# A change to a kernel

A Trainium2 kernel in Tile. Each change is traced through the code before it is run; then its result is given, and at the end why.

## The inputs

From the reference program:

~~~python
D_MODEL = 1024
BATCH = 1
SEQ = 512
DEPTH = 1
CHUNK = 64
BAND_PREV = 8
BAND = (BAND_PREV + 1) * CHUNK
REL_CLIP = 256
N_REL = REL_CLIP + CHUNK
W_A = D_MODEL // 2
HEAD_A = 64
H_A = W_A // HEAD_A
W_B = D_MODEL // 2
HEAD_B = 64
H_B = W_B // HEAD_B
DECAY_LORA = 64
A_LORA = 64
GATE_LORA = 128
D_FF = 4 * D_MODEL
ATT_COLS = 3 * W_A
RWKV_COLS = 3 * W_B + DECAY_LORA + A_LORA + GATE_LORA
GATE_COLS = 2 * D_MODEL
IN_COLS = ATT_COLS + RWKV_COLS + GATE_COLS
RMS_EPS = 1e-6
GN_EPS = HEAD_B * 1e-5
NEG_INF = -1e30
DEPTH_2 = 2
N_EVEN = (DEPTH_2 + 1) // 2
N_ODD = DEPTH_2 // 2
MIX_WIDTH = D_MODEL
HALF = MIX_WIDTH // 2
ML_HEADS = 4
ML_HD = HALF // ML_HEADS
ML_CHUNK = 64
FOX_HEADS = 8
FOX_HD = HALF // FOX_HEADS
FOX_QBLOCK = 128
SSM_HEADDIM = 64
SSM_HEADS = HALF // SSM_HEADDIM
SSM_GROUPS = 2
SSM_HPG = SSM_HEADS // SSM_GROUPS
SSM_STATE = 128
SSM_CONV = 4
SSM_CHUNK = 128
SSM_CONV_CH = HALF + 2 * SSM_GROUPS * SSM_STATE
POOL_WINDOWS = (2, 4, 8, 16)
FFN_CONV = 3
def setup_inputs(seed=0):
    out = dict(first_inputs(seed))
    for name, value in second_inputs(seed + 1).items():
        if name != "x":
            out[name + "_2"] = value
    return out
def setup_inputs(seed=0):
    import zlib
    import numpy as np
    out = dict(_drawn_inputs(seed))
    spreads = {}
    factors = {'ev_ml_norm_2': 8.0,
     'od_conv_b_2': 8.0,
     'od_d_skip_2': 8.0,
     'od_ssm_norm_2': 8.0,
     'od_pool_b_2': 8.0,
     'od_pool_scale_2': 2.824,
     'ffn_conv_b_2': 6.562}
    for name, (base, spread) in spreads.items():
        noise = np.random.default_rng([zlib.crc32(name.encode()), seed]).standard_normal(out[name].shape)
        drawn = base * np.exp(spread * noise) if base else spread * noise
        out[name] = __import__('jax').numpy.asarray(drawn.astype(out[name].dtype))
    for name, factor in factors.items():
        out[name] = (out[name] * factor).astype(out[name].dtype)
    return out
~~~

## The kernel

This version passes the check below. Parts that the changes do not touch are left out, as marked.

~~~python
import math
from contextlib import ExitStack
import numpy as np
import concourse.bass as bass
import concourse.tile as tile
from concourse import mybir
F32 = mybir.dt.float32
F32R = mybir.dt.float32r
BF16 = mybir.dt.bfloat16
AF = mybir.ActivationFunctionType
ALU = mybir.AluOpType
PSUM = bass.MemoryType.PSUM
D = 1024
S = 512
NT = 4
KD = 8
FF1 = 4096
FF2 = 2816
# ... lines 19 to 25 stand in the diff
    ("ln_x_w", 4), ("ln_x_b", 4),
    ("b_mq", 4), ("b_mk", 4), ("b_fq", 4), ("b_fk", 4), ("b_gate", 1),
    ("od_cw", 32), ("od_cb", 8), ("pool_b", 4), ("pool_s", 4), ("dt_bias", 1), ("a_log", 1),
    ("fcw0", 132), ("fcb0", 44), ("fcw1", 132), ("fcb1", 44),
]
COL, NPAR = {}, 0
for _n, _k in _COLS:
    COL[_n] = NPAR
    NPAR += _k
_ROWS = [
    ("post_mix_g", 1024), ("pre_ffn_g", 1024), ("post_ffn_g", 1024),
    ("ln1_g0", 1024), ("ln1_b0", 1024), ("ln2_g0", 1024), ("ln2_b0", 1024),
    ("ln1_g1", 1024), ("ln1_b1", 1024), ("ln2_g1", 1024), ("ln2_b1", 1024),
    ("b_mv", 512), ("b_mo", 512), ("b_fv", 512), ("ml_norm", 512), ("ssm_norm", 512), ("d_skip", 512),
]
ROW, NROW = {}, 0
for _n, _k in _ROWS:
    ROW[_n] = NROW
    NROW += _k
_CST = [
    ("bones", 128), ("gmask", 128), ("lmask", 128),
    ("reset", 512), ("rcnt", 64),
]
CST, NCST = {}, 0
for _n, _k in _CST:
    CST[_n] = NCST
    NCST += _k
def _constants():
    c = np.zeros((128, NCST), np.float32)
    def put(n, a):
        c[: a.shape[0], CST[n] : CST[n] + a.shape[1]] = a
    i = np.arange(128)
    put("bones", (i[:, None] // 64 == i[None, :] // 64) * 1.0)
    s, t = np.arange(64)[:, None], np.arange(64)[None, :]
    half = np.concatenate([(s < t) * 1.0, (s <= t) * 1.0], 1)
    put("gmask", np.concatenate([half, half], 0))
    lm = []
    for k in (16, 32):
        m = ((s // (2 * k) == t // (2 * k)) & ((s // k) % 2 == 1) & ((t // k) % 2 == 0)) * 1.0
        lm.append(np.concatenate([m, m], 0))
    put("lmask", np.concatenate(lm, 1))
    r = np.ones((128, 512))
    r[:, ::64] = 0.0
    put("reset", r)
    rc = np.zeros((128, 64))
    for g, w in enumerate((2, 4, 8, 16)):
        rc[:, g * 16 : g * 16 + 16] = 1.0 / np.minimum(np.arange(16) + 1, w)
    put("rcnt", rc)
    sel = np.zeros((32, 8, 128), np.float32)
    for h in range(8):
        sel[h, h, :] = 1.0
    return c, sel, np.eye(128, dtype=np.float32)
class Builder:
    def __init__(self, tc, A, dbg=None):
        self.tc, self.nc, self.A = tc, tc.nc, A
        self.dbg = dbg or {}
        self.n = 0
        self.first = {}
    def nm(self, s):
        self.n += 1
        return f"{s}_{self.n}"
    def pool(self, es, name, bufs=1, psum=False, side=None):
        kw = {"space": PSUM} if psum else {}
        if side:
            kw["side"] = side
        return es.enter_context(self.tc.tile_pool(name=name, bufs=bufs, reuse_waits="tile", **kw))
    def wchunk(self, src, a, b, keep=None):
        nc = self.nc
        n = a * b
        raw = self.wp.tile([128, 1024], F32, tag="raw", bufs=2, name=self.nm("raw"))[:, 0:n]
        nc.sync.dma_start(raw.rearrange("p (a b) -> p a b", a=a), src)
        pool, bufs = keep or (self.wp, 2)
        hi = pool.tile([128, 1024], F32R, tag="whi", bufs=bufs, name=self.nm("whi"))[:, 0:n]
        lo = pool.tile([128, 1024], F32R, tag="wlo", bufs=bufs, name=self.nm("wlo"))[:, 0:n]
        nc.scalar.activation(hi, raw, AF.Copy)
        nc.vector.tensor_tensor(lo, raw, hi.bitcast(F32), op=ALU.subtract)
# ... lines 102 to 108 left out
    def dense_A(self, xk, w, col0, pp, tag="mm", nf=2, half=None, ps=None, chunks=None):
        nc = self.nc
        K = len(xk)
        kc = 8 // nf
        if ps is None:
            ps = [pp.tile([128, 512], F32, tag=tag, name=self.nm("psA")) for _ in range(nf)]
        cs = slice(0, 512) if half is None else slice(half * 256, half * 256 + 256)
        for k0 in range(0, K, kc):
            hi, lo = chunks[k0 // kc] if chunks else self.chunk_A(w, col0, nf, k0)
            for f in range(nf):
                fs = slice(f * 128, f * 128 + 128)
                for a, wt in ((0, hi), (1, hi), (0, lo)):
                    for k in range(kc):
                        first = k0 == 0 and k == 0 and a == 0 and wt is hi
                        i = nc.tensor.matmul(
                            ps[f][:, cs], wt[:, k, fs], xk[k0 + k][a][:, cs],
                            start=first and half != 1,
                            stop=(k0 + kc >= K and k == kc - 1 and wt is lo), skip_group_check=half is not None,
                        )
                        if first and half == 0:
                            self.first[id(ps[f])] = i
                        elif first and half == 1:
                            self.order(self.first.pop(id(ps[f])), i)
        return ps
    def ahead(self, specs, pool, bufs=5):
        return [[self.chunk_A(w, c, nf, k0, (pool, bufs)) for k0 in range(0, KD, 8 // nf)] for w, c, nf in specs]
    def dense_A_start(self, xk, specs, pool=None, bufs=5, ch=None):
        ch = ch or self.ahead([(sp[0], sp[1], sp[4]) for sp in specs], pool, bufs)
        ps = [self.dense_A(xk, *sp, half=0, chunks=c) for sp, c in zip(specs, ch)]
        for p, sp, c in zip(ps, specs, ch):
            self.dense_A(xk, *sp, half=1, ps=p, chunks=c)
        return ps
    def dense_B(self, xk, w, col0, pp, tag="mm", width=512, toks=(0, 1, 2, 3), chunks=None):
# ... lines 142 to 146 left out
        else:
            two = [pp.tile([128, 512], F32, tag=tag, name=self.nm("psB")) for _ in range(2)]
# ... lines 149 to 165 left out
    def close_B(self, xk, w, pp, add, post, pool, rest=None, lag=1):
        a, b = rest or (0, len(xk))
        ps = self.dense_B(xk[a:b], w[a * 128 : b * 128, :], 0, pp)
# ... lines 169 to 171 left out
        ch = [self.chunk_B(w, 512, 512, 2 * k, (pool, 5)) for k in range(n)]
# ... lines 173 to 185 left out
    def split(self, src, hi, lo, lo_eng=None):
        nc = self.nc
        nc.scalar.activation(hi, src, AF.Copy)
        return (lo_eng or nc.vector).tensor_tensor(lo, src, hi.bitcast(F32), op=ALU.subtract)
    def xpair(self, pool, n, tag, bufs=1):
# ... lines 191 to 197 left out
    def to_T(self, xn, n, pair, t, pp, tag, k0=0):
        nc = self.nc
        hi, lo = pair
        for q in range(0, n, 4):
# ... lines 202 to 206 left out
            i = self.split(v, hi[:, k0 + q : k0 + q + m, t * 128 : t * 128 + 128], lo[:, k0 + q : k0 + q + m, t * 128 : t * 128 + 128])
# ... lines 208 to 215 left out
    def rsqrt(self, out, src, n, scale, eps):
        nc = self.nc
        nc.vector.tensor_scalar(out, src, scale, eps, op0=ALU.mult, op1=ALU.add)
# ... lines 219 to 251 left out
    def build(self, stop=None):
        tc, nc, A = self.tc, self.nc, self.A
        with ExitStack() as es:
# ... lines 255 to 265 left out
            with ExitStack() as es2:
                yp = self.pool(es2, "y1")
                self.ya = self.xpair(yp, 4, "ya")
# ... lines 269 to 278 left out
            self.layer0()
            if stop == "mix2":
                return self.finish()
            self.conv_ffn(0)
            if stop == "ffn2":
                return self.finish()
            self.layer1()
            if stop == "mix3":
                return self.finish()
            self.conv_ffn(1)
            self.xn_es.close()
    def finish(self):
        for t in range(4):
            self.nc.sync.dma_start(self.A["out"][t * 128 : t * 128 + 128, :], self.xN[:, t, :])
        self.xn_es.close()
    def block1_in(self, pool):
        nc, A = self.nc, self.A
        self.xT = hi, lo = self.xpair(self.xp, KD, "xT")
        with ExitStack() as es:
            ld = self.pool(es, "xload")
            pp = self.pool(es, "ps0", 1, psum=True)
            xs = [ld.tile([128, 1024], F32, name=self.nm("x")) for _ in range(4)]
            for t in range(4):
                nc.sync.dma_start(xs[t], A["x"][t * 128 : t * 128 + 128, :])
            ch = self.ahead([(A["w_in"], 3072, 2), (A["w_in"], 1536, 1)], pool, 3)
            junk = ld.tile([128, 1024], F32, name="junk")
            ps = [pp.tile([128, 512], F32, name=f"psT{k}") for k in range(8)]
            for t in range(4):
                r = self.stat(1)
                nc.scalar.activation(junk, xs[t], AF.Square, accum_out=r)
                i = self.rsqrt(r, r, 1, 1.0 / D, 1e-6)
                if t == 3:
                    for n in ("par", "cst"):
                        self.order(i, nc.gpsimd.dma_start(getattr(self, n), A[n]))
                nc.vector.tensor_scalar(xs[t], xs[t], r, None, op0=ALU.mult)
                for k in range(8):
                    nc.tensor.transpose(ps[k][:, t * 128 : t * 128 + 128], xs[t][:, k * 128 : k * 128 + 128], self.ident)
            for k in range(8):
                g = self.start[:, 128 + k : 129 + k]
                nc.scalar.activation(hi[:, k, :], ps[k], AF.Copy, scale=g)
                self.x_ready = nc.vector.scalar_tensor_tensor(lo[:, k, :], ps[k], g, hi[:, k, :].bitcast(F32), op0=ALU.mult, op1=ALU.subtract)
        return ch
    def block1_mix(self, es, stop, early_es, ch):
        nc, A = self.nc, self.A
        w_in = A["w_in"]
        xk = self.klist(self.xT)
        ps_es = ExitStack()
        mm = self.mm = self.pool(ps_es, "psmm", 2, psum=True)
        self.ax = self.pool(ps_es, "psax", 2, psum=True)
        self.ch = self.pool(ps_es, "psch", 1, psum=True)
        at_es = ExitStack()
        self.at = self.pool(at_es, "psat", 2, psum=True)
        self.po = self.pool(at_es, "pspo", 1, psum=True)
        self.nax = self.nch = 0
        rw_es = ExitStack()
        dp = self.pool(rw_es, "derived", side="right")
        rp = self.pool(rw_es, "rwkv", side="right")
        d = self.der = {}
        dr = rw_es.enter_context(self.tc.tile_pool(name="rwd", bufs=1, space=bass.MemoryType.DRAM))
        self.minv = [[dr.tile([4, 4, 2, 64, 64], F32, name=f"{n}{i}") for n in ("mD", "tD", "ttD")] for i in range(2)]
        def derive(name, src, n, s1, s2):
            d[name] = dp.tile([128, n], F32, name="d_" + name)
            self.order(self.x_ready, nc.vector.tensor_scalar(d[name], self.p(src, 0, n), s1, s2, op0=ALU.mult, op1=ALU.add))
        derive("omu", "shift_mu", 14, -1.0, 1.0)
        derive("w0h", "w0", 4, 0.5, 0.0)
        derive("a0h", "a0", 4, 0.5, 0.0)
        derive("kah", "k_a", 4, 0.5, 0.0)
        d["c1"] = dp.tile([128, 2], F32, name="d_c1")
        nc.vector.memset(d["c1"][:, 0:1], 8.0 * math.log(2.0))
# ... lines 348 to 368 stand in the diff
            for n in (1, 2):
                self.order(last, nc.gpsimd.dma_start(self.minv[i][n].rearrange("h c e s t -> (h c e s t)").rearrange("(p x) -> p x", p=128), z))
        self.after = None
        self.rwkv_half(0, xk, rp, early[1])
        with ExitStack() as es2:
            ap = self.pool(es2, "att")
            self.attention1(xk, ap)
        at_es.close()
        self.ax2 = self.pool(ps_es, "psax2", 2, psum=True)
        self.ch2 = self.pool(ps_es, "psch2", 1, psum=True)
        self.g_es = ExitStack()
        gp = self.pool(self.g_es, "gates")
        self.yb += [gp.tile([128, 512], F32, name=f"yb{i}") for i in (2, 3)]
        hb = gp.tile([128, 16], F32, name="hb")
        nc.vector.tensor_scalar(hb, self.p("gate_bias", 0, 16), 0.5, None, op0=ALU.mult)
        self.rwkv_half(1, xk, rp)
        self.gates = []
        def gate_pair(fp):
            for j in range(2):
# ... lines 388 to 403 stand in the diff
    def gate_mul(self, y, w, fp, gts):
        ps = self.dense_A(self.klist(y), self.A[w], fp * 256, self.mm)
        for f in range(2):
            self.nc.vector.tensor_tensor(gts[f], ps[f], gts[f], op=ALU.mult)
    def block1_out(self, es):
        nc, A = self.nc, self.A
        mm = self.mm
        xk = self.klist(self.xT)
        self.xn_es = ExitStack()
        self.xN = self.pool(self.xn_es, "xn", side="right").tile([128, 4, 1024], F32, name="xN")
        for t in range(4):
            nc.gpsimd.dma_start(self.xN[:, t, :], A["x"][t * 128 : t * 128 + 128, :])
        with ExitStack() as es2:
            mg = self.xpair(self.pool(es2, "mg", side="right"), 8, "mg")
            m_es = ExitStack()
            mp = self.pool(m_es, "merge")
            sb = self.xpair(mp, 4, "sb")
# ... lines 421 to 429 stand in the diff
                    nc.vector.tensor_tensor(gts[0][f], gts[0][f], gts[1][f], op=ALU.add)
                    self.split(gts[0][f], mg[0][:, fp * 2 + f, :], mg[1][:, fp * 2 + f, :])
            self.ps_es.close()
            m_es.close()
            self.g_es.close()
            np_ = self.pool(es2, "norm")
            g1 = self.brow(np_, "post_mix_g")
            g2 = self.brow(np_, "pre_ffn_g")
            pp = self.pool(es2, "psB", 8, psum=True)
            self.xT = self.xpair(self.xp, KD, "xT")
            u = np_.tile([128, 4, 1024], F32, name="u")
            ss = [self.sp.tile([128, 2], F32, name=self.nm("ss")) for _ in range(4)]
            junk = np_.tile([128, 1024], F32, name="junk")
            def add(t, j, ps):
                us = u[:, t, j * 512 : j * 512 + 512]
                nc.scalar.activation(us, ps, AF.Copy)
                self.sq_half(us, junk[:, j * 512 : j * 512 + 512], ss[t], j)
            def post(t):
                h2 = lambda a: [a[:, 0:512], a[:, 512:1024]]
                self.rms_apply(h2(u[:, t, :]), ss[t], g1, u[:, t, :])
                nc.vector.tensor_tensor(self.xN[:, t, :], self.xN[:, t, :], u[:, t, :], op=ALU.add)
                self.rms_n(h2(self.xN[:, t, :]), g2, u[:, t, :], junk)
                self.to_T(u[:, t, :], 8, self.xT, t, pp, "mm", 0)
            self.close_B(self.klist(mg), A["w_out"], pp, add, post, np_, lag=2)
    def block1_ffn(self):
        nc, A = self.nc, self.A
        xk = self.klist(self.xT)
        with ExitStack() as es:
            hp = self.pool(es, "hid")
            pp = self.pool(es, "psF", 8, psum=True)
            hid = self.xpair(hp, 12, "hid")
            rb = lambda: hp.tile([128, 512], F32, tag="r", bufs=2, name=self.nm("r"))
            with ExitStack() as es2:
                early = self.dense_A_start(xk, [(A["w_up"], fp * 256, pp, "mm", 2) for fp in range(3)], self.pool(es2, "early", side="right"), 6)
            up = self.pool(es, "u")
            g1 = self.brow(up, "post_ffn_g")
            u = up.tile([128, 4, 1024], F32, name="u")
            ss = [self.sp.tile([128, 2], F32, name=self.nm("ss")) for _ in range(4)]
            junk = up.tile([128, 1024], F32, name="junk")
            f0 = 0
            for stage, nf in enumerate((12, 12, 8)):
                if stage:
                    hid = self.xpair(hp, 12, "hid")
                for fp in range(nf // 2):
                    if f0 == 0 and fp < 3:
                        ps = early[fp]
                    else:
                        ps = self.dense_A(xk, A["w_up"], (f0 + fp * 2) * 128, pp)
                    for f in range(2):
                        k = fp * 2 + f
                        r = rb()
                        nc.scalar.activation(r, ps[f], AF.Relu)
                        nc.scalar.activation(hid[0][:, k, :], r, AF.Square)
                        nc.vector.tensor_tensor(r, r, r, op=ALU.mult)
                        nc.vector.tensor_tensor(hid[1][:, k, :], r, hid[0][:, k, :].bitcast(F32), op=ALU.subtract)
                w = A["w_down"][f0 * 128 : (f0 + nf) * 128, :]
                f0 += nf
                if stage < 2:
                    for j in range(2):
                        ps = self.dense_B(self.klist(hid, nf), w, j * 512, pp)
                        for t in range(4):
                            us = u[:, t, j * 512 : j * 512 + 512]
                            if stage == 0:
                                nc.scalar.activation(us, ps[t], AF.Copy)
                            else:
                                nc.vector.tensor_tensor(us, ps[t], us, op=ALU.add)
            self.xT = self.xpair(self.xp, KD, "xT")
            def add(t, j, ps):
                us = u[:, t, j * 512 : j * 512 + 512]
                nc.vector.tensor_tensor(us, ps, us, op=ALU.add)
                self.sq_half(us, junk[:, j * 512 : j * 512 + 512], ss[t], j)
            def post(t):
                self.rms_apply([u[:, t, 0:512], u[:, t, 512:1024]], ss[t], g1, u[:, t, :])
                nc.vector.tensor_tensor(self.xN[:, t, :], self.xN[:, t, :], u[:, t, :], op=ALU.add)
                self.to_T(self.xN[:, t, :], 8, self.xT, t, pp, "mm", 0)
            self.close_B(self.klist(hid, nf), w, pp, add, post, up)
    def close_ln(self, xk, w, gn, bn, np_, pp, last=False, rest=None):
        nc = self.nc
        g, b = self.brow(np_, gn), self.brow(np_, bn)
        if not last:
            self.xT = self.xpair(self.xp, KD, "xT")
        st = [self.sp.tile([128, 2, 6], F32, tag="bnst", bufs=8, name=self.nm("bnst")) for _ in range(4)]
# ... lines 512 to 518 left out
        def post(t):
            self.ln_apply(self.xN[:, t, :], st[t], g, b)
            if not last:
                self.to_T(self.xN[:, t, :], 8, self.xT, t, pp, "mm", 0)
# ... lines 523 to 525 left out
    def conv_ffn(self, l):
        nc, A = self.nc, self.A
        xk = self.klist(self.xT)
        up, dn = A[f"fup{l}"], A[f"fdn{l}"]
        with ExitStack() as es:
# ... lines 531 to 535 left out
            with ExitStack() as es2:
                early = self.dense_A_start(xk, [(up, c, pp, "mm", 2) for c in (0, FF2, 256)], self.pool(es2, "early"), 6)
            np_ = self.pool(es, "norm")
            for half, nf in enumerate((12, 10)):
                if half:
                    hid = self.xpair(hp, 12, "hid")
                for fp in range(nf // 2):
                    vs = []
                    for j in range(2):
                        if f0 == 0 and 2 * fp + j < 3:
                            ps = early[2 * fp + j]
                        else:
                            ps = self.dense_A(xk, up, j * FF2 + (f0 + fp * 2) * 128, pp)
                        for f in range(2):
                            ft = j * 22 + f0 + fp * 2 + f
                            v = vb()
                            nc.scalar.activation(v, ps[f], AF.Identity, scale=self.p(f"fcw{l}", 88 + ft), bias=self.p(f"fcb{l}", ft))
                            for tap, sh in ((1, 1), (0, 2)):
                                nc.vector.scalar_tensor_tensor(v[:, sh:], ps[f][:, : 512 - sh], self.p(f"fcw{l}", tap * 44 + ft), v[:, sh:], op0=ALU.mult, op1=ALU.add)
                            if j == 1:
                                nc.scalar.activation(v, v, AF.Silu)
                            vs.append(v)
                    for f in range(2):
                        k = fp * 2 + f
                        nc.vector.tensor_tensor(vs[f], vs[f], vs[2 + f], op=ALU.mult)
                        self.split(vs[f], hid[0][:, k, :], hid[1][:, k, :])
# ... lines 562 to 569 left out
                else:
                    self.close_ln(kl, w, f"ln2_g{l}", f"ln2_b{l}", np_, pp, last=(l == 1))
                f0 += nf
    def log1pexp_neg_abs(self, out, u):
        nc = self.nc
        nc.scalar.activation(out, u, AF.Abs)
        nc.scalar.activation(out, out, AF.Exp, scale=-1.0)
        nc.scalar.activation(out, out, AF.Ln, bias=1.0)
    def layer0(self):
        nc, A = self.nc, self.A
        xk = self.klist(self.xT)
        W = A["ev_w_in"]
        with ExitStack() as es:
            with ExitStack() as es2:
                lp = self.pool(es2, "l0")
                dr = es2.enter_context(self.tc.tile_pool(name="l0d", bufs=1, space=bass.MemoryType.DRAM))
                mm = self.mm = self.pool(es2, "psmm", 2, psum=True)
# ... lines 587 to 592 left out
                with ExitStack() as es3:
                    early = self.dense_A_start(xk, [(A["ev_wg"], 0, self.ax, "ax", 1), (W, 0, mm, "mm", 2), (W, 256, self.ax, "ax", 2)], self.pool(es3, "early"))
# ... lines 595 to 598 left out
                nc.scalar.activation(gu, ps, AF.Identity, bias=self.p("b_gate"))
# ... lines 600 to 615 left out
                nc.scalar.activation(em, em, AF.Exp, scale=-1.0)
# ... lines 617 to 628 left out
                def featT(col0, tag, half, scale, bias):
                    out = []
                    ps = early[1 + half] if col0 == 0 else self.dense_A(xk, W, col0 + half * 256, mm)
                    for f in range(2):
                        t = lp.tile([128, 512], F32, tag=tag, bufs=4, name=self.nm(tag))
                        ft = half * 2 + f
                        nc.scalar.activation(t, ps[f], AF.Identity, scale=scale, bias=bias(ft))
                        out.append(t)
# ... lines 637 to 640 left out
                mv = [lp.tile([128, 4, 132], F32, name=self.nm("mv")) for _ in range(4)]
                for t in range(4):
                    nc.gpsimd.memset(mv[t][:, :, 128:132], 1.0)
                for half in range(2):
                    ps = self.dense_B(xk, W, 1024 + half * 256, mm, width=256)
# ... lines 646 to 651 left out
                og = [lp.tile([128, 512], F32, name=self.nm("og")) for _ in range(4)]
                for half in range(2):
                    hs = slice(half * 256, half * 256 + 256)
                    ps = self.dense_B(xk, W, 1536 + half * 256, mm, width=256)
                    for t in range(4):
                        nc.vector.tensor_tensor(og[t][:, hs], ps[t], bo[:, hs], op=ALU.add)
                        nc.scalar.activation(og[t][:, hs], og[t][:, hs], AF.Tanh, scale=0.5)
# ... lines 659 to 672 left out
                for hf in range(2):
# ... lines 674 to 676 left out
                    ps = self.dense_B(xk, W, 3080 + hf * 256, mm, width=256)
                    for t in range(4):
                        nc.vector.tensor_tensor(fv[:, t, :], ps[t], bf[:, hf * 256 : hf * 256 + 256], op=ALU.add)
                    os_ = [lb.tile([128, 4, 128], F32, tag="o", bufs=2, name=self.nm("o")) for _ in range(2)]
# ... lines 681 to 683 left out
                    if hf == 1:
                        self.mix_part(self.klist(y)[0:6], A["ev_w_out"][0:768, :], mm)
# ... lines 686 to 692 left out
    def rows_to_T(self, o, hi, lo):
        nc = self.nc
        ps = self.at.tile([128, 512], F32, tag="ax", name=self.nm("psr"))
        for t in range(4):
            nc.tensor.transpose(ps[:, t * 128 : t * 128 + 128], o[:, t, :], self.ident)
        self.split(ps, hi, lo)
    def mlstm_head(self, h, lp, q, k, mv, og, M, sel, col, y):
# ... lines 700 to 702 left out
        po = [self.po.tile([128, 2, 132], F32, tag="po", name=self.nm("pho")) for _ in range(2)]
        for j in range(4):
# ... lines 705 to 708 left out
            if j < 3:
                nc.scalar.activation(w[:, 128:n], pM[:, 128 * j + 128 : 512], AF.Exp, bias=col[:, j, h : h + 1])
# ... lines 711 to 738 left out
    def layer1_z(self, xk, W, zs, half, mm):
        nc = self.nc
        hs = slice(half * 256, half * 256 + 256)
        ps = self.dense_B(xk, W, half * 256, mm, width=256)
        for t in range(4):
            nc.scalar.activation(zs[t][:, hs], ps[t], AF.Tanh, scale=0.5)
            nc.vector.scalar_tensor_tensor(zs[t][:, hs], zs[t][:, hs], 1.0, ps[t], op0=ALU.add, op1=ALU.mult)
    def layer1(self):
        nc, A = self.nc, self.A
        xk = self.klist(self.xT)
        W = A["od_w_in"]
        with ExitStack() as es:
            with ExitStack() as es2:
                lp = self.pool(es2, "l1")
                mm = self.mm = self.pool(es2, "psmm", 2, psum=True)
# ... lines 754 to 759 left out
                with ExitStack() as es3:
                    early = self.dense_A_start(xk, [(A["od_wg"], 0, ax, "ax", 1), (W, 1024, mm, "mm", 2), (W, 1280, ax, "ax", 2)], self.pool(es3, "early"))
# ... lines 762 to 765 left out
                nc.scalar.activation(dt, ps[0:32, :], AF.Identity, bias=self.p("dt_bias")[0:32])
# ... lines 767 to 782 left out
                for fp in (2, 3, 0, 1):
                    ps = early[fp - 1] if fp >= 2 else self.dense_A(xk, W, 512 + fp * 256, *((mm, "mm") if fp == 0 else (ax, "ax")))
                    for f in range(2):
                        ft = fp * 2 + f
                        v = lp.tile([128, 512], F32, name=self.nm("xbc"))
                        nc.scalar.activation(v, ps[f], AF.Identity, scale=self.p("od_cw", 24 + ft), bias=self.p("od_cb", ft))
                        for tap, sh in ((2, 1), (1, 2), (0, 3)):
                            nc.vector.scalar_tensor_tensor(v[:, sh:], ps[f][:, : 512 - sh], self.p("od_cw", tap * 8 + ft), v[:, sh:], op0=ALU.mult, op1=ALU.add)
                        nc.scalar.activation(v, v, AF.Silu)
                        xbc[ft] = v
                dsk = self.brow(lp, "d_skip", 512)
                xdt, xd = [], []
                for t in range(4):
# ... lines 796 to 803 left out
                    xdt.append(a)
                    xd.append(b)
# ... lines 806 to 808 left out
                def decay(h, j):
# ... lines 810 to 829 left out
                    if j < 3:
                        nc.scalar.activation(w[:, 128:n], pb[:, 128 * j + 128 : 512], AF.Exp, bias=nb)
# ... lines 832 to 851 left out
                zs = [lb.tile([128, 512], F32, name=self.nm("zs")) for _ in range(4)]
# ... lines 853 to 856 left out
                for fp in (1, 0):
                    ps = self.dense_A(xk, W, 1544 + fp * 256, mm)
                    for f in (1, 0):
                        g = fp * 2 + f
# ... lines 861 to 864 left out
                        for lv in range(g + 1):
                            sh = 1 << lv
                            s2 = lb.tile([128, 512], F32, tag="psum", bufs=3, name=self.nm("ps2"))
                            (nc.vector if g == 3 else nc.gpsimd).tensor_tensor(s2[:, sh:], s[:, sh:], s[:, : 512 - sh], op=ALU.add)
                            nc.scalar.activation(s2[:, 0:sh], s[:, 0:sh], AF.Copy)
# ... lines 870 to 876 left out
                        nc.scalar.activation(u, pg, AF.Identity, scale=self.p("pool_s", g), bias=pbs[:, g : g + 1])
                        self.split(u, y[0][:, 4 + g, :], y[1][:, 4 + g, :])
                    self.layer1_z(xk, W, zs, 1 - fp, mm)
                self.mix_part(self.klist(y)[4:8], A["od_w_out"][512:1024, :], mm)
                sn = self.brow(lb, "ssm_norm", 512)
                for t in range(4):
                    nc.vector.scalar_tensor_tensor(xd[t], xd[t], 0.5, zs[t], op0=ALU.mult, op1=ALU.mult)
                    ss = self.stat(1)
                    nc.scalar.activation(zs[t], xd[t], AF.Square, accum_out=ss)
                    self.rsqrt(ss, ss, 1, 1.0 / 512, 1e-5)
                    nc.vector.scalar_tensor_tensor(xd[t], xd[t], ss, sn, op0=ALU.mult, op1=ALU.mult)
                    self.to_T(xd[t], 4, y, t, ax, "ax", 0)
            with ExitStack() as es2:
                np_ = self.pool(es2, "norm")
                pp = self.pool(es2, "psB", 8, psum=True)
                self.close_ln(self.klist(y), A["od_w_out"], "ln1_g1", "ln1_b1", np_, pp, rest=(0, 4))
    def order(self, a, b):
        i = mybir.DependencyInfo(mybir.DependencyClass.NoSync, mybir.DependencyReason.SCHED_ONLY)
        self.tc.add_manual_dep(b.ins, a.ins.name, i, reason="order")
    def shift(self, ps, out, j):
        nc = self.nc
        nc.scalar.activation(out, ps, AF.Copy, scale=self.der["omu"][:, j : j + 1])
        nc.vector.scalar_tensor_tensor(
            out[:, 1:512], ps[:, 0:511], self.p("shift_mu", j), out[:, 1:512], op0=ALU.mult, op1=ALU.add)
    def axt(self, half, name):
        self.nax += 1
        pool = self.ax if half == 0 or self.nax % 2 else self.ax2
        return pool.tile([128, 512], F32, tag="ax", name=name)
    def cht(self, half, name):
        self.nch += 1
        pool = self.ch if half == 0 or self.nch % 2 else self.ch2
        return pool.tile([128, 512], F32, tag="ch", name=name)
    def rwkv_half(self, half, xk, rp, early=None):
        nc, A, d = self.nc, self.A, self.der
        mm = self.mm
        w_in = A["w_in"]
        def big(tag):
            return rp.tile([128, 512], F32, tag="u2", bufs=U2, name=self.nm(tag))
        def big4(tag):
            return rp.tile([128, 1024], F32, tag="u4", bufs=9, name=self.nm(tag))
        rkv = []
        for j, base in enumerate((1536, 2048, 2560)):
            if j == 0 and early:
                ps = early + self.dense_A(xk, w_in, base + half * 256 + 128, mm, nf=1)
            else:
                ps = self.dense_A(xk, w_in, base + half * 256, mm)
            row = []
            for f in range(2):
                t = rp.tile([128, 512], F32, tag="rkv" + str(j), bufs=2, name=self.nm("rkv"))
                self.shift(ps[f], t, j * 4 + half * 2 + f)
                row.append(t)
            rkv.append(row)
        KB, PR, bon, gt, eLCs, ri = [], [], [], [], [], []
        hold = self.after
        for f in range(2):
            sq = big("sq")
            i = nc.scalar.activation(sq, rkv[1][f], AF.Square, scale=self.p("k_k", half * 2 + f))
            if hold is not None:
                self.order(hold, i)
            pss = self.axt(half, self.nm("pss"))
            nc.tensor.matmul(pss, self.c("bones", 128), sq, start=True, stop=True)
            nc.vector.tensor_scalar(sq, pss, 1e-24, 65536.0, op0=ALU.max, op1=ALU.mult)
            ri.append(sq)
        lns = [nc.scalar.activation(ri[f], ri[f], AF.Ln) for f in range(2)]
        for f in range(2):
            i = nc.scalar.activation(ri[f], ri[f], AF.Exp, scale=-0.5, bias=d["c1"][:, 0:1])
            self.order(lns[1], i)
        v2 = lambda a: a.rearrange("p (c x) -> p c x", x=128)
        v4 = lambda a: a.rearrange("p (c x s) -> p c x s", x=2, s=64)
        v8 = lambda a: a.rearrange("p (c s) -> p c s", s=64)
        for f in range(2):
            ft = half * 2 + f
# ... lines 949 to 955 stand in the diff
            nc.scalar.activation(L, ps, AF.Tanh, bias=d["w0h"][:, ft : ft + 1], scale=0.5)
            nc.vector.tensor_scalar(L, L, -0.5 * E05, -0.5 * E05, op0=ALU.mult, op1=ALU.add)
            eLm = big("eLm")
            nc.vector.tensor_tensor_scan(eLm, self.c("reset", 512), L, 0.0, op0=ALU.mult, op1=ALU.add)
            eL = L
# ... lines 961 to 971 stand in the diff
            kb = big4("KB")
            pr = big4("PR")
            kq = kb.rearrange("p (c x s) -> p c x s", x=4, s=64)[:, :, 0::3, :]
            bq = kb.rearrange("p (c x) -> p c x", x=256)[:, :, 64:192]
            prv = pr.rearrange("p (c x) -> p c x", x=128)
            kkn = big("kkn")
            nc.vector.scalar_tensor_tensor(kkn, k, self.p("k_k", ft), ri[f], op0=ALU.mult, op1=ALU.mult)
            nc.vector.tensor_tensor(prv[:, :, 1:64], v8(kkn)[:, :, 1:64], v8(eL)[:, :, 0:63], op=ALU.mult)
            nc.scalar.activation(prv[:, :, 0:1], v8(kkn)[:, :, 0:1], AF.Copy)
            nc.gpsimd.tensor_tensor(prv[:, :, 64:128], v8(r), v8(eL), op=ALU.mult)
            nc.vector.scalar_tensor_tensor(kkn, ta, 1.0, kkn, op0=ALU.add, op1=ALU.mult)
            nc.vector.scalar_tensor_tensor(bq, v2(kkn), -0.5, v2(eLm), op0=ALU.mult, op1=ALU.mult)
            nc.vector.tensor_scalar(ta, ta, 1.0, d["kah"][:, ft : ft + 1], op0=ALU.subtract, op1=ALU.mult)
            nc.vector.scalar_tensor_tensor(ta, ta, 1.0, k, op0=ALU.add, op1=ALU.mult)
            nc.gpsimd.tensor_tensor(kq, v4(ta), v4(eLm), op=ALU.mult)
            nc.vector.scalar_tensor_tensor(ta, r, self.p("r_k", ft), ta, op0=ALU.mult, op1=ALU.mult)
            psb = self.axt(half, self.nm("psb"))
            nc.tensor.matmul(psb, self.c("bones", 128), ta, start=True, stop=True)
            bo = big("bon")
            nc.vector.tensor_tensor(bo, psb, v, op=ALU.mult)
            bon.append(bo)
            eLC = rp.tile([128, 8, 1], F32, tag="eLC", bufs=4, name=self.nm("eLC"))
            nc.vector.tensor_copy(eLC, v8(eL)[:, :, 63:64])
            eLCs.append(eLC)
            KB.append(kb)
            PR.append(pr)
        kbe2 = [big("KBE") for _ in range(4)]
        vw2 = [big("VW") for _ in range(4)]
        KBE = [kbe2[c // 2][:, (c % 2) * 256 : (c % 2) * 256 + 256] for c in range(8)]
        VW = [vw2[c // 2][:, (c % 2) * 256 : (c % 2) * 256 + 256] for c in range(8)]
        for c in range(8):
            wh = slice(64, 128) if c % 2 == 0 else slice(0, 64)
            nc.gpsimd.memset(VW[c][wh, :], 0.0)
        for cp in range(4):
            ps = self.axt(half, self.nm("pst"))
            for f in range(2):
                nc.tensor.transpose(ps[:, f * 128 : f * 128 + 128], rkv[2][f][:, cp * 128 : cp * 128 + 128], self.ident)
            nc.scalar.activation(VW[2 * cp][0:64, :], ps[0:64, 0:256], AF.Copy)
            nc.vector.tensor_copy(VW[2 * cp + 1][64:128, :], ps[64:128, 0:256])
            ps = self.axt(half, self.nm("pst"))
            for e in range(2):
                c = 2 * cp + e
                for f in range(2):
                    nc.tensor.transpose(ps[:, e * 256 + f * 128 : e * 256 + f * 128 + 128], KB[f][:, c * 128 : c * 128 + 128], self.ident)
            nc.scalar.activation(kbe2[cp], ps, AF.Copy)
        G = [big4("G").rearrange("p (c x) -> p c x", c=8) for _ in range(4)]
        gm = self.c("gmask", 128).unsqueeze(1).to_broadcast([128, 4, 128])
        for f in range(2):
            for c0 in (0, 4):
                pg = [self.axt(half, self.nm("psg")) for _ in range(2)]
                for c in range(c0, c0 + 4):
                    for hp in range(2):
                        hs = slice(hp * 64, hp * 64 + 64)
                        cs = slice(c * 128, c * 128 + 128)
                        nc.tensor.matmul(pg[hp][:, (c - c0) * 128 : (c - c0 + 1) * 128], KB[f][hs, cs], PR[f][hs, cs], start=True, stop=True)
                for hp in range(2):
                    nc.vector.tensor_tensor(
                        G[2 * f + hp][:, c0 : c0 + 4, :], pg[hp].rearrange("p (a x) -> p a x", a=4), gm, op=ALU.mult)
        mD, tD, ttD = self.minv[half]
        dma = nc.sync.dma_start
        hf = lambda e: slice(64, 128) if e == 0 else slice(0, 64)
        for h in range(4):
            for e in range(2):
                dma(mD[h, :, e].rearrange("c s t -> s c t"), G[h].rearrange("p (c e) x -> p c e x", e=2)[hf(e), :, e, 0:64])
        wk = big("wk")
        wk2 = big("wk2")
        MB, Tb = wk[:, 0:256], wk[:, 256:512]
        TbT, tmp = wk2[:, 0:256], wk2[:, 256:512]
# ... lines 1040 to 1062 left out
        for f in range(2):
# ... lines 1064 to 1086 left out
            TT.append(Tt)
        St = [rp.tile([128, 2, 128], F32, tag="S", bufs=3, name=self.nm("S")) for _ in range(3)]
        for s in St:
            nc.gpsimd.memset(s, 0.0)
        yT = [big("yT") for _ in range(2)]
        gsq = [big("gsq") for _ in range(2)]
# ... lines 1093 to 1102 left out
        for c in range(8):
# ... lines 1104 to 1109 left out
            U = rp.tile([128, 256], F32, tag="U", bufs=2, name=self.nm("U"))
# ... lines 1111 to 1115 left out
            if c < 7:
                for f in range(2):
                    fs = slice(f * 128, f * 128 + 128)
                    nc.tensor.matmul(pc[:, 256 + f * 128 : 384 + f * 128], KBE[c][:, fs], VW[c][:, fs], start=True, stop=True, skip_group_check=True)
# ... lines 1120 to 1145 left out
        for f in range(2):
# ... lines 1147 to 1152 left out
            rs.append(pv)
        rst = gsq
        lns = [nc.scalar.activation(rst[f], rs[f], AF.Ln, scale=1.0 / 64, bias=d["c1"][:, 1:2]) for f in range(2)]
        for f in range(2):
            i = nc.scalar.activation(rst[f], rst[f], AF.Exp, scale=-0.5)
            self.order(lns[1], i)
        for f in range(2):
            ft = half * 2 + f
            nc.vector.scalar_tensor_tensor(yT[f], yT[f], self.p("ln_x_w", ft), rst[f], op0=ALU.mult, op1=ALU.mult)
            nc.vector.scalar_tensor_tensor(yT[f], yT[f], self.p("ln_x_b", ft), bon[f], op0=ALU.add, op1=ALU.add)
            nc.gpsimd.tensor_tensor(self.yb[ft], yT[f], gt[f], op=ALU.mult)
    def attention1(self, xk, ap):
        nc, A = self.nc, self.A
        mm = self.mm
        w_in = A["w_in"]
# ... lines 1168 to 1173 left out
        for hf in range(2):
            qk = []
            for base, sc in ((0, 0.125), (512, 1.0)):
                ps = self.dense_A(xk, w_in, base + hf * 256, mm)
                row = []
                for f in range(2):
                    t = ap.tile([128, 512], F32, tag=f"qk{base}", bufs=2, name=self.nm("qk"))
                    nc.scalar.activation(t, ps[f], AF.Copy, scale=sc)
                    row.append(t)
                qk.append(row)
            v = ap.tile([128, 4, 256], F32, tag="v", bufs=1, name=self.nm("v"))
            ps = self.dense_B(xk, w_in, 1024 + hf * 256, mm, width=256)
            for t in range(4):
                nc.scalar.activation(v[:, t, :], ps[t], AF.Copy)
            o = [ap.tile([128, 4, 128], F32, tag="o", bufs=2, name=self.nm("o")) for _ in range(2)]
# ... lines 1189 to 1191 left out
            for f in range(2):
                self.rows_to_T(o[f], self.ya[0][:, 2 * hf + f, :], self.ya[1][:, 2 * hf + f, :])
    def attention_heads(self, ap, heads):
        nc, at = self.nc, self.at
        units = [(hd, t) for hd in heads for t in range(4)]
        st = {}
        def scores(u):
# ... lines 1199 to 1210 left out
            sb = ap.tile([128, 512], F32, tag="sb", bufs=SBB, name=self.nm("sb"))
            nc.vector.tensor_tensor_reduce(out=sb[:, 0:n], in0=ps[:, 0:n], in1=bf(t), op0=ALU.add, op1=ALU.min,
                                           scale=-1.0, scalar=3e38, accum_out=sm[:, t : t + 1])
            nc.scalar.activation(sb[:, 0:n], sb[:, 0:n], AF.Exp, scale=-1.0, bias=sm[:, t : t + 1], accum_out=sm[:, 4 + t : 5 + t])
            st[u] = sb
        def transposes(u):
            n = 128 * (units[u][1] + 1)
            sb = st[u]
            pt = at.tile([128, 512], F32, tag="ax", name=self.nm("pspt"))
            for j in range(n // 128):
                nc.tensor.transpose(pt[:, j * 128 : j * 128 + 128], sb[:, j * 128 : j * 128 + 128], self.ident)
# ... lines 1222 to 1227 left out
        def values(u):
            hd, t = units[u]
            h, v, o = hd[2:5]
            sm, po, _ = st[id(hd)]
# ... lines 1232 to 1246 left out
def _lay_out(i):
# ... lines 1248 to 1268 left out
    a["par"] = np.concatenate([colpack(cols[n]) for n, _ in _COLS], 1)
# ... lines 1270 to 1277 left out
    a["rows"] = np.concatenate([rows[n].reshape(-1) for n, _ in _ROWS])[None, :]
    dist = np.arange(128)[:, None] + 384 - np.arange(512)[None, :]
    a["relE"] = f("rel_bias")[0][:, np.clip(dist, -63, 256) + 63]
    for n in ("w_in", "w2", "a2", "g2", "proj_a", "proj_b", "w_out", "w_up", "w_down"):
# ... lines 1282 to 1296 left out
def kernel(**inputs):
# ... lines 1298 to 1301 left out
    A = {n: nc.dram_tensor(n, v.shape, mybir.dt.from_np(v.dtype), kind="ExternalInput").ap() for n, v in arrays.items()}
    A["out"] = nc.dram_tensor("out", (S, D), F32, kind="ExternalOutput").ap()
# ... lines 1304 to 1307 left out
~~~

## The check

Each version is built for the chip and then run in the instruction-level simulator with its race detector on. The run must end, and the outputs must be finite and agree with the reference within bounds. A version can fail by a data race, a semaphore race, a deadlock, NaN or inf, wrong values, a read of memory that it has not written, or a refusal by the build. The simulator fills memory that was never written with NaN and refuses most reads of bytes that still belong to an earlier tile. Tile gives a tile its slot at its first write; tiles of one tag take their slots in the order in which the code first writes them, while other ready work may be reordered; a deadlock over slots is found when the kernel is built.

## Change 1, to the kernel above

~~~diff
--- before.py
+++ after.py
@@ -19,7 +19,7 @@
 ALPHA = math.sqrt(2.0)
 E05 = math.exp(-0.5)
 NEG = -1e30
-U2 = 16
+U2 = 17
 SBB = 3
 _COLS = [
     ("gate_bias", 16), ("shift_mu", 14), ("w0", 4), ("a0", 4), ("k_k", 4), ("k_a", 4), ("r_k", 4),
@@ -348,21 +348,21 @@
         nc.vector.memset(d["c1"][:, 1:2], 64e-5)
         early = [self.dense_A(xk, w_in, 3072, mm, chunks=ch[0]), self.dense_A(xk, w_in, 1536, self.ax, "ax", nf=1, chunks=ch[1])]
         early_es.close()
-        lora = self.lora = dp.tile([128, 2, 512], F32, name="lora")
-        nc.sync.dma_start(lora[0:64, 0, :], A["w2"])
-        nc.sync.dma_start(lora[64:128, 0, :], A["a2"])
-        nc.sync.dma_start(lora[:, 1, :], A["g2"])
-        lw = self.lw = dp.tile([128, 2, 512], F32, name="lw")
+        lora = self.lora = [rp.tile([128, 512], F32, tag="u2", bufs=U2, name=self.nm("lora")) for _ in range(2)]
+        nc.sync.dma_start(lora[0][0:64, :], A["w2"])
+        nc.sync.dma_start(lora[0][64:128, :], A["a2"])
+        nc.sync.dma_start(lora[1][:, :], A["g2"])
+        lw = self.lw = [rp.tile([128, 512], F32, tag="u2", bufs=U2, name=self.nm("lw")) for _ in range(2)]
         ps = early[0]
         for f in range(2):
             sh = rp.tile([128, 512], F32, tag="u2", bufs=U2, name=self.nm("sh"))
             self.shift(ps[f], sh, 12 + f)
             if f == 0:
-                nc.scalar.activation(lw[0:64, 0, :], sh[0:64, :], AF.Tanh)
-                nc.vector.tensor_copy(lw[64:128, 0, :], sh[64:128, :])
+                nc.scalar.activation(lw[0][0:64, :], sh[0:64, :], AF.Tanh)
+                nc.vector.tensor_copy(lw[0][64:128, :], sh[64:128, :])
             else:
                 nc.scalar.activation(sh, sh, AF.Tanh, scale=0.5)
-                last = nc.vector.tensor_scalar(lw[:, 1, :], sh, 0.5, 0.5, op0=ALU.mult, op1=ALU.add)
+                last = nc.vector.tensor_scalar(lw[1][:, :], sh, 0.5, 0.5, op0=ALU.mult, op1=ALU.add)
         z = rp.tile([128, 1024], F32, tag="u4", bufs=9, name="zero")
         nc.gpsimd.memset(z, 0.0)
         for i in range(2):
@@ -388,16 +388,15 @@
                 ps = self.dense_A(xk, w_in, 3328 + j * 1024 + fp * 256, mm)
                 row = []
                 for f in range(2):
-                    gt = gp.tile([128, 512], F32, tag="gate", bufs=13, name=self.nm("gate"))
+                    gt = gp.tile([128, 512], F32, tag="gate", bufs=16, name=self.nm("gate"))
                     ft = j * 8 + fp * 2 + f
                     nc.scalar.activation(gt, ps[f], AF.Tanh, scale=0.5, bias=hb[:, ft : ft + 1])
                     nc.vector.tensor_scalar(gt, gt, 0.5, 0.5, op0=ALU.mult, op1=ALU.add)
                     row.append(gt)
                 self.gates.append(row)
-        self.gate_pair = gate_pair
-        for fp in range(3):
+        for fp in range(4):
             gate_pair(fp)
-        for fp in range(3):
+        for fp in range(4):
             self.gate_mul(self.ya, "proj_a", fp, self.gates[2 * fp])
         rw_es.close()
         self.ps_es = ps_es
@@ -421,9 +420,6 @@
             for k in range(4):
                 self.split(self.yb[k], sb[0][:, k, :], sb[1][:, k, :])
             for fp in range(4):
-                if fp == 3:
-                    self.gate_pair(fp)
-                    self.gate_mul(self.ya, "proj_a", fp, self.gates[2 * fp])
                 gts = self.gates[2 * fp : 2 * fp + 2]
                 self.gate_mul(sb, "proj_b", fp, gts[1])
                 for f in range(2):
@@ -949,7 +945,7 @@
             fs = slice(ft * 128, ft * 128 + 128)
             r, k, v = rkv[0][f], rkv[1][f], rkv[2][f]
             ps = self.axt(half, self.nm("psl"))
-            i = nc.tensor.matmul(ps, self.lora[0:64, 0, fs], self.lw[0:64, 0, :], start=True, stop=True)
+            i = nc.tensor.matmul(ps, self.lora[0][0:64, fs], self.lw[0][0:64, :], start=True, stop=True)
             if hold is not None:
                 self.order(hold, i)
             L = big("L")
@@ -961,11 +957,11 @@
             nc.scalar.activation(eL, eLm, AF.Exp)
             nc.scalar.activation(eLm, eLm, AF.Exp, scale=-1.0)
             ps = self.axt(half, self.nm("psl"))
-            nc.tensor.matmul(ps, self.lora[64:128, 0, fs], self.lw[64:128, 0, :], start=True, stop=True)
+            nc.tensor.matmul(ps, self.lora[0][64:128, fs], self.lw[0][64:128, :], start=True, stop=True)
             ta = big("ta")
             nc.scalar.activation(ta, ps, AF.Tanh, bias=d["a0h"][:, ft : ft + 1], scale=0.5)
             ps = self.axt(half, self.nm("psl"))
-            nc.tensor.matmul(ps, self.lora[:, 1, fs], self.lw[:, 1, :], start=True, stop=True)
+            nc.tensor.matmul(ps, self.lora[1][:, fs], self.lw[1][:, :], start=True, stop=True)
             g = big("g")
             nc.scalar.activation(g, ps, AF.Copy)
             gt.append(g)
~~~

### Trace

1. The diff, hunk by hunk.
- `U2` goes from 16 to 17, the slot count of tag `u2` in pool `rwkv` (2 KiB per partition per slot).
- `lora` and `lw`, each one `[128, 2, 512]` tile in pool `derived`, become two `[128, 512]` tiles each under tag `u2`, with their three DMAs and three writes re-indexed.
- `gate` goes from 13 to 16 buffers, and `gate_pair` and the `proj_a` `gate_mul` now run for four `fp` instead of three.
- `block1_out` loses the late `gate_pair` and `gate_mul` for `fp == 3`.
- Three `psl` matmuls in `rwkv_half` read `lora[0]`, `lora[1]`, `lw[0]` and `lw[1]`.

2. Space. `derived` loses 2 × 4 KiB, `rwkv` gains 2 KiB and `gates` gains 3 × 2 KiB. The sum is −8 + 2 + 6 = 0 KiB. The two sides differ (`rwkv` and `derived` on the right, `gates` on the default side), but the total while all three are open is unchanged. After `rw_es.close()` only the larger `gates` remains, 6 KiB above before. `xn`, `mg` and `merge` then open beside it; the total cannot be formed from the printed lines, and the growth is small.

3. Are the new tiles fully written before their reads? `lora[0]` gets rows 0:64 from `w2` and 64:128 from `a2`; `lora[1]` gets all rows from `g2`. `lw[0]` gets rows 0:64 from the Tanh and 64:128 from the copy at `f == 0`; `lw[1]` gets all rows at `f == 1`. The matmuls read `[0:64]` with `[0:64]`, `[64:128]` with `[64:128]` and full with full. Operand partitions agree and the values equal the former ones. This closes.

4. Gates. Four calls make 4 × 2 × 2 = 16 tiles in 16 slots, so none waits for another. Inside the loop `self.gates` is filled before `self.gates[2 * fp]` is read, for `fp` 0 to 3. `gate_mul` with `proj_a` reads `self.ya`, finished in `attention1`. The removed block did the same work later, with the same `self.mm`. Its reader of `xk` remains inside `block1_mix`, where `self.xT` is unchanged. This closes.

5. How long do the four new `u2` tiles hold their slots? Their last readers are the `psl` matmuls of `self.rwkv_half(1, xk, rp)`, since `lora[0]`, `lora[1]` and both `lw` tiles are read for every `f` of both halves. So through all of half 0 four of the 17 slots are occupied. That leaves 13, where the passing code had 16. Question: does half 0 ever need more than 13 at once?

6. Count of `u2` tiles in half 0, by first write.
- Two `sq` (kept as `ri`) end with the `kkn` line of their `f`.
- Per `f`: `L`/`eL`, `eLm`, `ta`, `g`, `kkn`, `bo`. All but `g` and `bo` end inside that `f` iteration, after the `eLC` copy at the latest.
- `gt.append(g)` keeps `g` until `nc.gpsimd.tensor_tensor(self.yb[ft], yT[f], gt[f], op=ALU.mult)`, and `bon.append(bo)` keeps `bo` until the `ln_x_b` line. Both stand at the end of the half. After the loop the held set is 2 `g` + 2 `bo` = 4, plus the 4 persistent tiles = 8.
- During `f = 1` the set is 4 persistent, `g` 0, `bo` 0, `ri[1]` and at most six of its own: 12 or so. That fits in 17.

7. Next, `kbe2 = [big("KBE") for _ in range(4)]` and `vw2 = [big("VW") for _ in range(4)]`. The VW memsets and the `cp` loop write all eight: 8 + 8 = 16 slots. Their printed reader is in `for c in range(8)`: `nc.tensor.matmul(pc[:, 256 + f * 128 : ...], KBE[c][:, fs], VW[c][:, fs], ...)`. Each tile holds two chunks, so the first of them cannot be released before `c = 1` of that loop.

8. Then `wk = big("wk")` and `wk2 = big("wk2")`, with `MB, Tb` in the first and `TbT, tmp` in the second. `wk` takes slot 17. `wk2` would be the eighteenth live tile, and there are 17. In the passing code the same point held 4 + 8 + 2 = 14 of 16, so it fitted with two to spare.

9. Can some slot be released before `wk2` is first written?
- Persistent four: they need half 1's `psl` matmuls for `f = 1`. Those come after `ps` tiles emptied into half 1's `L`, `ta` and `g`, themselves later `u2` tiles, which take slots only after `wk2` in the code's order.
- `g` and `bo`: they need `yT` and `rst`, whose tiles `yT` and `gsq` are also later `u2` allocations.
- KBE and VW: they need the chunk loop to reach `c = 1`. That loop follows the inversion ending in `TT.append(Tt)`. Its lines are partly left out, but the names `Tb`, `TbT` and `tmp` show the block inverse being formed in `wk` and `wk2` together.
- `wk`: it holds `MB` and `Tb`, the partners of `TbT` and `tmp` in the same inversion, so its last use would not precede `wk2`'s first write.

10. Could the printed KBE matmul for chunks 0 and 1 run early and free a slot? In half 0 `cht` always takes `self.ch`, a pool of one buffer under tag `ch`. If `pc` comes from it, `c = 1` gets its buffer only when the readers of `c = 0` are done, and `U` of `c = 0` stands between. The lines that fill `U` and allocate `pc` are left out, so this part is an inference. Against it, `yT` is waiting too: with `wk` and `wk2` gone the held set is 16, `yT` takes two more for 18, and the pressure returns even there.

11. Could the order of first writes save it? The VW memsets depend on nothing else, and the KBE copies depend only on `KB`; all eight precede `wk` under the tag's order. Reordering of other ready work releases none of the 16 tiles of step 7.

12. Weighing. Values, shapes, gates and space close. The slot count does not: 4 persistent + 2 `g` + 2 `bo` + 4 KBE + 4 VW + `wk` + `wk2` = 18 against `U2 = 17`, with each release behind work that needs the missing slot. This holds on every schedule in half 0. The forecast is a deadlock over `u2` slots, found at the build; the remaining doubt lies in the omitted inversion lines.

Verdict before the run: it deadlocks (chance of passing: 8 in 100).

### Result

The version deadlocked.

~~~text
DeadlockException: Deadlock detected!
Tile S_486_2879 (needed by I-2882, InstMemset from kernel.py::1086) is waiting for a slot of tag 'S' of pool 'rwkv' (bufs=3); all of that tag's slots are held by S_130_950, S_131_951, S_132_952.
Tile psu_139_980 (needed by I-981, InstMatmult from kernel.py::1095) is waiting for a slot of tag 'ch' of pool 'psch' (bufs=1); all of that tag's slots are held by psu_137_962.
Tile wk2_116_717 (needed by I-724, InstTensorTensor from kernel.py::1046) is waiting for a slot of tag 'u2' of pool 'rwkv' (bufs=17); all of that tag's slots are held by KBE_87_596, KBE_88_597, KBE_89_598, KBE_90_599, VW_91_600, VW_92_601, VW_93_602, VW_94_603, bon_72_556, bon_85_592, g_67_539, g_80_575, lora_25_314, lora_26_315, lw_27_319, lw_28_320, wk_115_716.
Tile whi_638_3940 (needed by I-3942, InstActivation from kernel.py::100) is waiting for a slot of tag 'whi' of pool 'wts' (bufs=2); all of that tag's slots are held by whi_628_3860, whi_633_3900.
Tile raw_657_4045 (needed by I-4046, InstDMACopy from kernel.py::96) is waiting for a slot of tag 'raw' of pool 'wts' (bufs=2); all of that tag's slots are held by raw_637_3938, raw_642_3978.
If the tiles on a line above must be live at the same time, raise bufs= for their tag or give some of them another tag.
  line 1300, in kernel: with tile.TileContext(nc) as tc:
~~~

## Trying a fix

Step 12 found this fault: `wk2_116_717` is its missing eighteenth tile, and the seventeen holders listed under `u2` include `lora_25_314`, `lora_26_315`, `lw_27_319` and `lw_28_320`. The repair tried here keeps those four out of `u2` during half 0, without widening half 1.

~~~diff
--- before.py
+++ after.py
@@ -349,9 +349,11 @@
         early = [self.dense_A(xk, w_in, 3072, mm, chunks=ch[0]), self.dense_A(xk, w_in, 1536, self.ax, "ax", nf=1, chunks=ch[1])]
         early_es.close()
-        lora = self.lora = [rp.tile([128, 512], F32, tag="u2", bufs=U2, name=self.nm("lora")) for _ in range(2)]
+        lora_es = ExitStack()
+        lt = self.pool(lora_es, "lora")
+        lora = self.lora = [lt.tile([128, 512], F32, name=self.nm("lora")) for _ in range(2)]
         nc.sync.dma_start(lora[0][0:64, :], A["w2"])
         nc.sync.dma_start(lora[0][64:128, :], A["a2"])
         nc.sync.dma_start(lora[1][:, :], A["g2"])
-        lw = self.lw = [rp.tile([128, 512], F32, tag="u2", bufs=U2, name=self.nm("lw")) for _ in range(2)]
+        lw = self.lw = [lt.tile([128, 512], F32, name=self.nm("lw")) for _ in range(2)]
         ps = early[0]
         for f in range(2):
@@ -371,4 +373,9 @@
         self.after = None
         self.rwkv_half(0, xk, rp, early[1])
+        keep = [rp.tile([128, 512], F32, tag="u2", bufs=U2, name=self.nm("keep")) for _ in range(4)]
+        for dst, src in zip(keep, lora + lw):
+            nc.vector.tensor_copy(dst, src)
+        self.lora, self.lw = keep[0:2], keep[2:4]
+        lora_es.close()
         with ExitStack() as es2:
             ap = self.pool(es2, "att")
~~~

Half 0 returns to 14 live `u2` tiles at `wk2` and, with `yT` and `gsq`, 16, within 17. In half 1 the four copies end at the `psl` matmuls of `f = 1`, before the KBE peak. The 8 KiB pool closes before `att` and `gates` open, so their totals stay as in the change. The new risks are the left-out allocations and waits of attention on the copies; both look small, though the space total rests partly on unseen lines. Chance of passing: 80 in 100.

The patched version passed the check.

The run confirms that half 0 builds with `lora` and `lw` outside `u2`, and that four copies carry the right values into half 1; the patched version was not run on a chip. The patch cures the fault. It gives up `u2` storage in half 0, and any `att` tile placed on the closed pool's bytes waits for the copies. The forecast's 16 assumes `wk` and `wk2` released, which rests on left-out lines.

## Why change 1 failed

The deciding rule comes from the message: tiles that must be live together need that many `bufs`. A tile whose last reader stands in a later phase counts at the peak of each phase in between, so `lora` and `lw` count at half 0's peak although half 0 reads them only in its early `psl` matmuls.

Before the change they stood in pool `derived`, outside the count of `u2`, and the same point needed 14 of 16 slots.

On a chip. The build stops while the instructions are being ordered, so no program exists and nothing reaches a chip.

The trace in hindsight. Steps 8 and 9 decided it. Steps 9 and 10 rested in part on left-out inversion and `pc` lines. The message settles both doubts: `wk_115_716` is still held, and all eight KBE and VW tiles are too.

To carry over. When tiles that outlive a phase move into a shared tag, count every tile of that tag that must be live together at the phase's peak, the moved ones included, and compare the sum with `bufs`; raising it by fewer than the moved tiles is safe only if the old peak, counted so, left the difference spare.
